# Staged-batch stores rewritten to stay inside their own batch, with part of the rows moved to the GpSimd queue under per-kind semaphores

A Trainium2 kernel in Tile, reviewed for correctness before it was run.

## The reference

~~~python
import numpy as np
def setup_inputs():
    batch, length, dim = (32, 4096, 256)
    window_size = 64
    stride = 32
    return {'x': np.random.randn(batch, length, dim).astype(np.float32), 'window_size': window_size, 'stride': stride}
def reference(x: np.ndarray, window_size: int, stride: int) -> np.ndarray:
    batch, length, dim = x.shape
    n_windows = (length - window_size) // stride + 1
    result = np.zeros((batch, n_windows, window_size, dim), dtype=np.float32)
    for i in range(n_windows):
        start = i * stride
        result[:, i] = x[:, start:start + window_size].copy()
    return result
import numpy as _np_drawn
_drawn = setup_inputs
def setup_inputs():
    _np_drawn.random.seed(210685406)
    return _drawn()
~~~

## The kernel before

This version passed the check below.

~~~python
from contextlib import ExitStack
import concourse.bass as bass
import concourse.tile as tile
from concourse import mybir
from concourse._compat import with_exitstack
DIRECT, IN, OUT = 32768, 16384, 16384
class Copier:
    def __init__(self, x, out, B, L, D, W, S, n_win):
        assert W == 2 * S and L % S == 0
        self.x, self.out = x, out
        self.B = B
        self.blk = S * D
        self.nb = L // S
        self.nw = n_win
    def xap(self, block, dims):
        return bass.AP(self.x.tensor, self.x.offset + block * self.blk, dims)
    def oap(self, half_window, dims):
        return bass.AP(self.out.tensor, self.out.offset + half_window * self.blk, dims)
    def windows(self, q, b, w0, n, half=None, piece=DIRECT):
        blk = self.blk
        row = [1, 2 * blk if half is None else blk]
        h = half or 0
        return q.dma_start(
            out=self.oap((b * self.nw + w0) * 2 + h, [[2 * blk, n], row]),
            in_=self.xap(b * self.nb + w0 + h, [[blk, n], row]),
            max_dma_last_dim=piece,
        )
    def load(self, q, t, b, c, rows):
        p, step, n, unit = rows
        return q.dma_start(
            out=t[p : p + (n - 1) * step + 1 : step, :],
            in_=self.xap(b * self.nb + c + p // unit, [[step // unit * self.blk, n], [1, self.blk]]),
            max_dma_last_dim=IN,
        )
    def store(self, q, t, b, c, rows, half):
        p, step, n, unit = rows
        w = b * self.nw + c + p // unit - half
        return q.dma_start(
            out=self.oap(2 * w + half, [[2 * step // unit * self.blk, n], [1, self.blk]]),
            in_=t[p : p + (n - 1) * step + 1 : step, :],
            max_dma_last_dim=OUT,
        )
class Staging:
    def __init__(self, c, tc, pool, dtype, items, bufs):
        self.c, self.items = c, items
        self.tiles = [pool.tile([128, c.blk], dtype, name=f"xb{i}") for i in range(bufs)]
        self.loaded = [tc.alloc_semaphore(f"loaded{i}") for i in range(bufs)]
        self.stored = [tc.alloc_semaphore(f"stored{i}") for i in range(bufs)]
        self.spilt = tc.alloc_semaphore("spilt")
        self.ended = tc.alloc_semaphore("ended")
        self.count = {sem: 0 for sem in (*self.loaded, *self.stored, self.spilt, self.ended)}
        self.after_load, self.after_store = {}, {}
    def issue(self, dma, sem):
        dma.then_inc(sem, 16)
        self.count[sem] += 16
    def load(self, q, g):
        i = g % len(self.tiles)
        b = self.items[g]
        if self.count[self.stored[i]]:
            q.wait_ge(self.stored[i], self.count[self.stored[i]])
        parts = [(k, 4, 32, 1) for k in range(4)] if g == 0 else [(0, 1, 128, 1)]
        for rows in parts:
            self.issue(self.c.load(q, self.tiles[i], b, 0, rows), self.loaded[i])
        self.after_load[g] = self.count[self.loaded[i]]
    def put(self, q, g, part, half, sem):
        k, n = part
        i = g % len(self.tiles)
        self.issue(self.c.store(q, self.tiles[i], self.items[g], 0, (k, n, 128 // n, 1), half), sem)
    def store(self, q, g):
        i = g % len(self.tiles)
        q.wait_ge(self.loaded[i], self.after_load[g])
        for half in (0, 1):
            n = 1 if (2 * g + half) % 4 == 3 else 2
            for k in range(n):
                self.put(q, g, (k, n), half, self.stored[i])
        self.after_store[g] = self.count[self.stored[i]]
    def store_pair(self, q, g):
        for k in (g, g + 1):
            q.wait_ge(self.loaded[k % len(self.tiles)], self.after_load[k])
        even, odd = (0, 2), (1, 2)
        for k, part, half in ((g, even, 1), (g, odd, 0), (g + 1, odd, 0), (g + 1, even, 1)):
            self.put(q, k, part, half, self.spilt)
        self.put(q, g, even, 0, self.ended)
        q.wait_ge(self.spilt, self.count[self.spilt])
        for k, part, half in ((g + 1, even, 0), (g, odd, 1), (g + 1, odd, 1)):
            self.put(q, k, part, half, self.ended)
    def wait_stored(self, q, g):
        if g in self.after_store:
            q.wait_ge(self.stored[g % len(self.tiles)], self.after_store[g])
        else:
            q.wait_ge(self.spilt, self.count[self.spilt])
    def run(self, q):
        bufs = len(self.tiles)
        for first in range(0, len(self.items), bufs):
            group = range(first, min(first + bufs, len(self.items)))
            for g in group:
                self.load(q, g)
            pair = group[-1] == len(self.items) - 1
            for g in group[:-2] if pair else group:
                self.store(q, g)
            if pair:
                self.store_pair(q, group[-2])
@with_exitstack
def kernel_body(
    ctx: ExitStack,
    tc: tile.TileContext,
    x: bass.AP,
    window_size: bass.AP,
    stride: bass.AP,
    out: bass.AP,
):
    nc = tc.nc
    W, S = int(window_size), int(stride)
    B, L, D = x.shape
    n_win = (L - W) // S + 1
    assert out.shape == (B, n_win, W, D)
    c = Copier(x, out, B, L, D, W, S, n_win)
    staged = [1, 4, 7, 10, 13, 16, 19, 22, 24, 26, B - 3, B - 2]
    place = {b: g for g, b in enumerate(staged)}
    direct = [b for b in range(B) if b not in staged]
    pool = ctx.enter_context(tc.tile_pool(name="xb", bufs=1))
    st = Staging(c, tc, pool, x.dtype, staged, 6)
    ring_d, ring_s, ring_r = nc.sync, nc.scalar, nc.gpsimd
    done = tc.alloc_semaphore("done")
    rest = tc.alloc_semaphore("rest")
    back = {i: tc.alloc_semaphore(f"back{i}") for i in (7, 11, 16, 17)}
    total = {done: 0, rest: 0, **dict.fromkeys(back.values(), 0)}
    def count(dma, sem):
        dma.then_inc(sem, 16)
        total[sem] += 16
    def blocks(part):
        for b, w, half in part:
            count(c.windows(ring_d, b, w, 16, half), done)
    def remainder(b, w, n, half=None, piece=DIRECT, sem=rest):
        count(c.windows(ring_r, b, w, n, half, piece), sem)
    first, last = 48, B - 1
    halves = [(b, w + (15 if w >= first else 0), half) for b in direct for w in range(0, 112, 16) for half in (0, 1)]
    spoilt = {(b + d, 0 if d > 0 else c.nw - 16, 0 if d > 0 else 1): g for b, g in place.items() for d in (1, -1) if b + d in direct}
    halves = [h for h in halves if h not in spoilt]
    spoilt = sorted(spoilt, key=spoilt.get)
    with tc.tile_critical():
        st.run(ring_s)
        pairs = iter([(first + d, half) for d in (0, 2) for half in (0, 1)])
        for i, b in enumerate(direct[:-1]):
            if i in (8, 9, 12, 13):
                w, half = next(pairs)
                remainder(last, w, 2, half, DIRECT // 2)
            if i == 4:
                remainder(last, first + 4, 11)
            remainder(b, first, 15, piece=DIRECT // 2 if i in (1, 3, 4, 15, 18) else DIRECT, sem=back.get(i, rest))
        ring_r.drain()
        blocks(halves[:1])
        ring_d.wait_ge(back[7], 16)
        blocks(halves[1:2])
        ring_d.wait_ge(back[11], 16)
        blocks(halves[2:3])
        ring_d.wait_ge(back[16], 16)
        blocks(halves[3:4])
        ring_d.wait_ge(back[17], 16)
        blocks(halves[4:])
        for h in spoilt:
            b = h[0] + (-1 if h[1] == 0 else 1)
            st.wait_stored(ring_d, place[b])
            blocks([h])
        total[st.ended] = st.count[st.ended]
        for sem, n in total.items():
            ring_d.wait_ge(sem, n)
_INS = ['x', 'window_size', 'stride']
_OUTS = [((32, 127, 64, 256), 'float32')]
_NUMBERS = {'window_size': 64, 'stride': 32}
def kernel(**inputs):
    import numpy as _np
    import concourse.bacc as _bacc
    import concourse.tile as _tile
    from concourse import mybir as _mybir
    from concourse.bass_utils import run_bass_kernel_spmd as _run
    nc = _bacc.Bacc("TRN2", target_bir_lowering=False, num_devices=1)
    arrays, args = {}, []
    for name in _INS:
        if name in _NUMBERS:
            args.append(_NUMBERS[name])
            continue
        a = _np.ascontiguousarray(inputs[name])
        if a.dtype.kind in "iu":
            a = a.astype(_np.int64)
        arrays[f"in_{name}_dram"] = a
        args.append(nc.dram_tensor(f"in_{name}_dram", a.shape, _mybir.dt.from_np(a.dtype), kind="ExternalInput").ap())
    for i, (shape, dtype) in enumerate(_OUTS):
        dt = _mybir.dt.from_np(_np.dtype(dtype))
        args.append(nc.dram_tensor(f"out_{i}_dram", shape, dt, kind="ExternalOutput").ap())
    with _tile.TileContext(nc) as tc:
        kernel_body(tc, *args)
    r = _run(nc, [arrays], core_ids=[0])
    got = tuple(r.results[0][f"out_{i}_dram"] for i in range(len(_OUTS)))
    return got[0]
~~~

## The change

The kernel copies overlapping windows: 20 batches go DRAM to DRAM, and 12 batches are loaded once into six SBUF buffers and stored twice, as left and right window halves. The new version stores exactly 127 windows per half. No batch spills into its neighbour, and the repair writes and the special last pair go away. About a quarter of each half's windows, every fourth from 67 to 123, are stored from the GpSimd queue, paced behind the Activation queue's stores. Separate `load`, `left`, `right` and `odd` semaphores per buffer govern buffer reuse and the final wait.

~~~diff
--- before.py
+++ after.py
@@ -43,64 +43,57 @@
 class Staging:
     def __init__(self, c, tc, pool, dtype, items, bufs):
         self.c, self.items = c, items
         self.tiles = [pool.tile([128, c.blk], dtype, name=f"xb{i}") for i in range(bufs)]
-        self.loaded = [tc.alloc_semaphore(f"loaded{i}") for i in range(bufs)]
-        self.stored = [tc.alloc_semaphore(f"stored{i}") for i in range(bufs)]
-        self.spilt = tc.alloc_semaphore("spilt")
-        self.ended = tc.alloc_semaphore("ended")
-        self.count = {sem: 0 for sem in (*self.loaded, *self.stored, self.spilt, self.ended)}
-        self.after_load, self.after_store = {}, {}
-    def issue(self, dma, sem):
+        self.sems = {k: [tc.alloc_semaphore(f"{k}{i}") for i in range(bufs)] for k in ("load", "left", "right", "odd")}
+        self.count = {sem: 0 for sems in self.sems.values() for sem in sems}
+        self.at = {("odd", g): 32 * (g // bufs + 1) for g in range(len(items))}
+    def issue(self, dma, kind, g):
+        sem = self.sems[kind][g % len(self.tiles)]
         dma.then_inc(sem, 16)
         self.count[sem] += 16
+        if kind != "odd":
+            self.at[kind, g] = self.count[sem]
+    def wait(self, q, kind, g):
+        if (kind, g) in self.at:
+            q.wait_ge(self.sems[kind][g % len(self.tiles)], self.at[kind, g])
+    def tile(self, g):
+        return self.tiles[g % len(self.tiles)]
     def load(self, q, g):
-        i = g % len(self.tiles)
-        b = self.items[g]
-        if self.count[self.stored[i]]:
-            q.wait_ge(self.stored[i], self.count[self.stored[i]])
+        for kind in ("left", "right", "odd"):
+            self.wait(q, kind, g - len(self.tiles))
         parts = [(k, 4, 32, 1) for k in range(4)] if g == 0 else [(0, 1, 128, 1)]
         for rows in parts:
-            self.issue(self.c.load(q, self.tiles[i], b, 0, rows), self.loaded[i])
-        self.after_load[g] = self.count[self.loaded[i]]
-    def put(self, q, g, part, half, sem):
-        k, n = part
-        i = g % len(self.tiles)
-        self.issue(self.c.store(q, self.tiles[i], self.items[g], 0, (k, n, 128 // n, 1), half), sem)
+            self.issue(self.c.load(q, self.tile(g), self.items[g], 0, rows), "load", g)
+    def put(self, q, kind, g, half, k, step, n):
+        self.issue(self.c.store(q, self.tile(g), self.items[g], 0, (half + k, step, n, 1), half), kind, g)
     def store(self, q, g):
-        i = g % len(self.tiles)
-        q.wait_ge(self.loaded[i], self.after_load[g])
-        for half in (0, 1):
-            n = 1 if (2 * g + half) % 4 == 3 else 2
-            for k in range(n):
-                self.put(q, g, (k, n), half, self.stored[i])
-        self.after_store[g] = self.count[self.stored[i]]
-    def store_pair(self, q, g):
-        for k in (g, g + 1):
-            q.wait_ge(self.loaded[k % len(self.tiles)], self.after_load[k])
-        even, odd = (0, 2), (1, 2)
-        for k, part, half in ((g, even, 1), (g, odd, 0), (g + 1, odd, 0), (g + 1, even, 1)):
-            self.put(q, k, part, half, self.spilt)
-        self.put(q, g, even, 0, self.ended)
-        q.wait_ge(self.spilt, self.count[self.spilt])
-        for k, part, half in ((g + 1, even, 0), (g, odd, 1), (g + 1, odd, 1)):
-            self.put(q, k, part, half, self.ended)
-    def wait_stored(self, q, g):
-        if g in self.after_store:
-            q.wait_ge(self.stored[g % len(self.tiles)], self.after_store[g])
-        else:
-            q.wait_ge(self.spilt, self.count[self.spilt])
+        self.wait(q, "load", g)
+        for half, kind in enumerate(("left", "right")):
+            rows = [(0, 2, 64)] if (2 * g + half) % 4 == 3 else [(0, 4, 32), (2, 4, 32)]
+            for k, step, n in (*rows, (1, 4, 32), (3, 4, 16)):
+                self.put(q, kind, g, half, k, step, n)
+    def odd(self, q, g, half):
+        self.wait(q, "load", g)
+        self.wait(q, *(("left", g) if half else ("right", g - 1)))
+        self.put(q, "odd", g, half, 67, 4, 15)
+    def groups(self):
+        n = len(self.tiles)
+        return [range(k, min(k + n, len(self.items))) for k in range(0, len(self.items), n)]
     def run(self, q):
-        bufs = len(self.tiles)
-        for first in range(0, len(self.items), bufs):
-            group = range(first, min(first + bufs, len(self.items)))
+        for group in self.groups():
             for g in group:
                 self.load(q, g)
-            pair = group[-1] == len(self.items) - 1
-            for g in group[:-2] if pair else group:
+            for g in group:
                 self.store(q, g)
-            if pair:
-                self.store_pair(q, group[-2])
+    def run_odd(self, q):
+        for g in range(len(self.items)):
+            for half in (0, 1):
+                self.odd(q, g, half)
+    def finish(self, q):
+        for g in self.groups()[-1]:
+            for kind in ("left", "odd", "right"):
+                self.wait(q, kind, g)
 @with_exitstack
 def kernel_body(
     ctx: ExitStack,
     tc: tile.TileContext,
@@ -115,9 +108,8 @@
     n_win = (L - W) // S + 1
     assert out.shape == (B, n_win, W, D)
     c = Copier(x, out, B, L, D, W, S, n_win)
     staged = [1, 4, 7, 10, 13, 16, 19, 22, 24, 26, B - 3, B - 2]
-    place = {b: g for g, b in enumerate(staged)}
     direct = [b for b in range(B) if b not in staged]
     pool = ctx.enter_context(tc.tile_pool(name="xb", bufs=1))
     st = Staging(c, tc, pool, x.dtype, staged, 6)
     ring_d, ring_s, ring_r = nc.sync, nc.scalar, nc.gpsimd
@@ -134,11 +126,8 @@
     def remainder(b, w, n, half=None, piece=DIRECT, sem=rest):
         count(c.windows(ring_r, b, w, n, half, piece), sem)
     first, last = 48, B - 1
     halves = [(b, w + (15 if w >= first else 0), half) for b in direct for w in range(0, 112, 16) for half in (0, 1)]
-    spoilt = {(b + d, 0 if d > 0 else c.nw - 16, 0 if d > 0 else 1): g for b, g in place.items() for d in (1, -1) if b + d in direct}
-    halves = [h for h in halves if h not in spoilt]
-    spoilt = sorted(spoilt, key=spoilt.get)
     with tc.tile_critical():
         st.run(ring_s)
         pairs = iter([(first + d, half) for d in (0, 2) for half in (0, 1)])
         for i, b in enumerate(direct[:-1]):
@@ -147,8 +136,9 @@
                 remainder(last, w, 2, half, DIRECT // 2)
             if i == 4:
                 remainder(last, first + 4, 11)
             remainder(b, first, 15, piece=DIRECT // 2 if i in (1, 3, 4, 15, 18) else DIRECT, sem=back.get(i, rest))
+        st.run_odd(ring_r)
         ring_r.drain()
         blocks(halves[:1])
         ring_d.wait_ge(back[7], 16)
         blocks(halves[1:2])
@@ -157,15 +147,12 @@
         ring_d.wait_ge(back[16], 16)
         blocks(halves[3:4])
         ring_d.wait_ge(back[17], 16)
         blocks(halves[4:])
-        for h in spoilt:
-            b = h[0] + (-1 if h[1] == 0 else 1)
-            st.wait_stored(ring_d, place[b])
-            blocks([h])
-        total[st.ended] = st.count[st.ended]
-        for sem, n in total.items():
-            ring_d.wait_ge(sem, n)
+        for sem in (*back.values(), rest):
+            ring_d.wait_ge(sem, total[sem])
+        st.finish(ring_d)
+        ring_d.wait_ge(done, total[done])
 _INS = ['x', 'window_size', 'stride']
 _OUTS = [((32, 127, 64, 256), 'float32')]
 _NUMBERS = {'window_size': 64, 'stride': 32}
 def kernel(**inputs):
~~~

## The check

The check is the build for the chip, then a run in the instruction-level simulator with its race detector on. The run must end, and the outputs must be finite and agree with the reference within bounds. The ways it can end:

A. it passes
B. a data race: two accesses to the same memory (SBUF, PSUM or DRAM) that nothing orders, a PSUM bank conflict among them
C. a semaphore race: a wait that different increments can meet, or an increment or clear that is not ordered with a wait and can change what the wait sees
D. deadlock or hang: instructions wait on each other for ever, whether the build finds the cycle, the simulator stops, or the run times out
E. NaN or inf turns up in an output or on the way
F. wrong values: finite, but they differ from the reference by more than the check allows
G. a read of memory that was never written or still holds another tile's data, or an access out of bounds
H. the build refuses the kernel: no space, an operand or instruction that the hardware rules do not allow, or a check of the builder such as low-precision accumulation
I. the chip stops the program with an error

## The review, before the run

**Coverage, staged batches.** `put` passes partition `half + k`. `Copier.store` subtracts `half` again, so the first window is k and the source row is block k + half.
- The even windows are `(0, 2, 64)`, or `(0, 4, 32)` plus `(2, 4, 32)`. Both give 0..126, 64 windows.
- `(1, 4, 32)` gives 1..125, 32 windows.
- `(3, 4, 16)` gives 3..63, and the odd part `67, 4, 15` gives 67..123. Together they are 31 windows.
- The sum is 127, each written once per half.
- The highest partition for half 1 is 1 + 126 = 127, and the slice ends at 128. Nothing leaves the tile or the batch.

**Coverage, direct batches.** `halves` covers windows 0..47 and 63..126, and `remainder` covers 48..62. The last batch gets 52..62 plus four pair calls for 48..51. No output byte has two writers, so dropping `spoilt` is sound. Interleaved strided writes without ordering were already present in the version that passed (even and odd rows, both halves).

**Counts.**
- `load[0]` reaches 64 for g=0 (four parts) and 80 for g=6. Other buffers reach 16 and 32.
- `left` gets four DMAs per item: 64, then 128.
- `right` gets four DMAs for even g (64, 128) and three for odd g (48, 96). Items g and g+6 have the same parity.
- `odd` gets two DMAs per item: 32, then 64. This matches `32 * (g // bufs + 1)`.
- Every wait uses the full total of its item, so no partial DMA completion can satisfy it.
- `run` is traced before `run_odd`, so every `at` entry that `run_odd` looks up exists. Only `("right", -1)` is absent, and it is rightly skipped.

**Buffer reuse.** `load(g)` for g ≥ 6 waits for `left`, `right` and `odd` of g-6, which covers every reader of that tile. GpSimd reads only after `self.wait(q, "load", g)`.

**Deadlock.** Loads 6..11 wait for odd 0..5. Those need loads 0..5, left 0..5 and right 0..4, all issued by Activation before its first reuse wait. GpSimd issues its remainders before `run_odd` without any wait, so `back[...]` on the sync queue does not depend on the new code. There is no cycle.

**Semaphore ordering, the least trusted place.**
- GpSimd's waits on `load(g)` and `left(g)` precede odd(g), which gates load(g+6). Later increments are therefore ordered after them.
- Its waits on right 0..4 precede odd(5), which gates load 11 and hence all stores of the second group.
- The exception is `right(5)`, waited for at 48 in odd(6, 0). Store 11 increments the same semaphore, and nothing orders that increment after this GpSimd wait.
- The wait still cannot be met early. Activation itself waits for `right[5] >= 48` in `load(11)` before issuing store 11, so the first 48 always come from store 5.
- The earlier version had the same shape: sync waited for `stored[0] >= 64` while store 6 could already be incrementing it. It passed.

**End.** `finish` waits for the final `left`, `odd` and `right` totals on all six buffers, since the last group is 6..11. `back`, `rest` and `done` (280 × 16) are also waited for. `ring_r.drain()` follows the odd stores.

**Build limits.** Six tiles of 32 KiB per partition take 192 KiB, unchanged and below the roughly 208 KiB that the Trainium skill's SBUF page gives as usable. Kernel semaphores rise from 20 to 30, under the 256 on the core, of which some are reserved. The GpSimd SBUF-to-DRAM stores are plain copies with no cast, with the partition step only in dim 0.

**Numerics.** These are fp32 copies. Each tile is fully loaded before it is read, so there are no uninitialised reads.

Chances: A 86%, B 3%, C 4%, D 3%, E 0.5%, F 1%, G 0.5%, H 1.5%, I 0.5%.
Forecast: A

## The result

The version passed the check. It also gave the right result on a Trainium2 chip.

## Which parts matter

Each of these was run through the same check:

- the change without its part at lines 119 to 119 (from `place = {b: g for g, b in enumerate(staged)}`) of the kernel before: passed the check

## Why

The version passed, and each risky place is closed by a line of code or by a count.

**Reuse of the six buffers.** The tile of item g is read by the Activation queue's stores and by GpSimd's odd stores. `load` waits on `("left", "right", "odd")` of item `g - len(self.tiles)`, which covers all of these readers. The odd totals are filled in beforehand: `self.at = {("odd", g): 32 * (g // bufs + 1) ...}`. This matters because `st.run(ring_s)` is traced before `st.run_odd(ring_r)`, and `wait` skips silently when `(kind, g) in self.at` is false. Had the odd entry been recorded at issue like the other kinds, `load(6)` would have carried no odd wait. It could then overwrite tile 0 while GpSimd still had to read it (not run).

**Counts that differ by kind.** `left` always gets four DMAs, so 64 and then 128. `right` gets four for even g and three for odd g, because `(2 * g + half) % 4 == 3` holds only for half 1 with g odd. The waits take `self.at[kind, g]` from the real running count, so `right` of item 5 is awaited at 48. A fixed 64 would have hung: on Activation `load(11)` precedes `store(11)`, so the wait would need increments that stand behind it (not run).

**Progress between the two queues.** In Activation's code order, loads 0 to 5 come first, then stores 0 to 5, then loads 6 to 11, then stores 6 to 11. The reuse waits in loads 6 to 11 need odd 0 to 5. Those need loads 0 to 5, left 0 to 5 and right 0 to 4, all issued before the first reuse wait, so there is no cycle. If `odd(5, 1)` had waited on left 6, `load(11)` would stand before `store(6)` on Activation and wait for odd 5, while odd 5 waited for `store(6)` (not run).

**One wait with later increments unordered after it.** `odd(6, 0)` waits for `right` of item 5 at 48, and `store(11)` adds to the same semaphore without being ordered after that wait. The wait cannot be met early, because Activation's own wait for 48 in `load(11)` stands before `store(11)`. The check accepted this.

**DRAM writes.** `put` adds `half` to the start partition and `Copier.store` subtracts it from the window. Each half therefore gets windows 0 to 126 once: 64 even, 32 at 1 to 125, 16 at 3 to 63 and 15 at 67 to 123. With `half` missing in `put`, the right half would start at window -1, in the previous batch's rows for any batch but the first (not run). Since nothing spills any more, the direct blocks need neither the `spoilt` list nor its waits.

**The end.** `finish` waits for the full `left`, `odd` and `right` totals of items 6 to 11, one for each buffer. The sync queue also waits for `back`, `rest` and `done`, the last at 280 × 16.

**What is not settled.** The run that leaves out the change at line 119 restores the `place` line, which the new code never uses, so its pass says nothing about the mechanism. No run removed a wait. The waits of `odd` on `left` and `right` look like pacing rather than protection, since the odd stores only read the loaded tile and write rows of their own; whether the check passes without them is not run.

## On a chip

The chip result was also right, though no number of runs is shown. On the chip the engines that share a DMA finish independently; the Trainium skill's page "DMA: Bandwidth & Descriptors" says increments from DMAs in flight on one semaphore can mix, so that a wait for less than the total of them all can pass before one has landed. By the code, every wait on a staging semaphore asks for the running total through its item, and the next item's DMAs on that semaphore are issued after that total has been reached.

## The review in hindsight

The forecast was right. The deciding step was counting `right` separately from `left` (48 and 96 for odd g) and following those numbers into `load(11)` and `odd(6, 0)`. Together with the gating of load 11 by odd(5), that showed the only wait whose semaphore gets unordered later increments, and why it cannot be met early: "Activation itself waits for `right[5] >= 48` in `load(11)` before issuing store 11". The comparison with the earlier version's `stored[0]` wait, which had passed with the same shape, rightly lowered the chance of C.

The review noted that `run` is traced before `run_odd`, but used it only to show that `run_odd` finds its entries. It did not say that the opposite lookup, `load` asking for `odd`, works only because those entries are filled in beforehand. Its conclusion on buffer reuse depends on that. The change description's "About a quarter of each half's windows" is too high: the odd part is 15 of 127.

## What to carry to other kernels

When readers of a staging buffer move to another queue, check that the reload waits for every reader, and that each expected total is known when the wait is written, above all where the helper skips unknown entries. Count increments per kind and per trip, because one branch can give odd trips three DMAs where even trips get four. When a wait's semaphore also gets later increments, look for an earlier wait on the producing queue for the same or a higher value. The DMA page of the Trainium skill, "DMA: Bandwidth & Descriptors", gives the reason to wait for the total of all DMAs in flight on the semaphore.
